# Double-buffered expert accumulator in PSUM, with the residual add of a finished token tile moved later in the next tile's chunk loop and the mixer bank ring cut from six to four

A Trainium2 kernel in raw Bass, reviewed for correctness before it was run.

## The reference

~~~python
import jax, jax.numpy as jnp
from jax import lax
import numpy as np
D_MODEL = 1024
BATCH = 1
SEQ = 512
DEPTH = 2
EPS = 1e-6
HEAD_DIM = 64
MIX_WIDTH = D_MODEL
N_GROUPS = 4
GROUP_WIDTH = MIX_WIDTH // N_GROUPS
POOL_WINDOWS = (2, 4, 8, 16)
POOL_GROUP = GROUP_WIDTH // len(POOL_WINDOWS)
SWA_Q_HEADS = GROUP_WIDTH // HEAD_DIM
SWA_KV_HEADS = 2
SWA_GQA = SWA_Q_HEADS // SWA_KV_HEADS
SWA_WINDOW = 128
SWA_BLOCK = SWA_WINDOW
CONV_WIDTH = 3
DIFF_HEADS = GROUP_WIDTH // HEAD_DIM
DIFF_QK_DIM = HEAD_DIM // 2
DIFF_V_DIM = HEAD_DIM
Q_BLOCK = 128
SPLITS = (GROUP_WIDTH,
          SWA_Q_HEADS * HEAD_DIM, SWA_KV_HEADS * HEAD_DIM, SWA_KV_HEADS * HEAD_DIM,
          GROUP_WIDTH, GROUP_WIDTH, GROUP_WIDTH,
          DIFF_HEADS * 2 * DIFF_QK_DIM, DIFF_HEADS * 2 * DIFF_QK_DIM, DIFF_HEADS * DIFF_V_DIM)
IN_PROJ_WIDTH = sum(SPLITS)
PEER_HEADS = 8
PEER_KEYS = 128
PEER_EXPERTS = PEER_KEYS * PEER_KEYS
PEER_QUERY_DIM = 256
PEER_HALF = PEER_QUERY_DIM // 2
PEER_TOPK = 16
PEER_TOKEN_BLOCK = 128
kernel_name = "hymba_pool_swa_conv_diff_peer"
def rms_norm(x, g):
    xf = x.astype(jnp.float32)
    y = xf * lax.rsqrt(jnp.mean(xf * xf, axis=-1, keepdims=True) + EPS)
    return (y * g.astype(jnp.float32)).astype(x.dtype)
def head_norm(y, g):
    b, s, w = y.shape
    nh = w // HEAD_DIM
    return rms_norm(y.reshape(b, s, nh, HEAD_DIM), g.reshape(nh, HEAD_DIM)).reshape(b, s, w)
def split_cols(z, sizes):
    out, off = [], 0
    for n in sizes:
        out.append(z[..., off:off + n])
        off += n
    return out
def alibi_slopes(n):
    return jnp.exp2(-8.0 * jnp.arange(1, n + 1, dtype=jnp.float32) / n)
def pool_mixer(p, w_pool):
    b, s, _ = p.shape
    pf = p.astype(jnp.float32).reshape(b, s, len(POOL_WINDOWS), POOL_GROUP)
    cs = jnp.cumsum(pf, axis=1)
    t = jnp.arange(s)
    pooled = []
    for gi, w in enumerate(POOL_WINDOWS):
        c = cs[:, :, gi]
        lagged = jnp.pad(c, ((0, 0), (w, 0), (0, 0)))[:, :s]
        cnt = jnp.minimum(t + 1, w).astype(jnp.float32)[None, :, None]
        pooled.append((c - lagged) / cnt)
    d = (jnp.stack(pooled, axis=2) - pf).astype(p.dtype)
    return jnp.einsum('bsgc,gcd->bsgd', d, w_pool).reshape(b, s, GROUP_WIDTH)
def swa_sink_attention(q, k, v, qn_g, kn_g, sinks, slopes):
    b, s, _ = q.shape
    nb = s // SWA_BLOCK
    q = rms_norm(q.reshape(b, s, SWA_KV_HEADS, SWA_GQA, HEAD_DIM), qn_g)
    k = rms_norm(k.reshape(b, s, SWA_KV_HEADS, HEAD_DIM), kn_g)
    v = v.reshape(b, s, SWA_KV_HEADS, HEAD_DIM)
    qb = q.reshape(b, nb, SWA_BLOCK, SWA_KV_HEADS, SWA_GQA, HEAD_DIM)
    def banded(a):
        ap = jnp.pad(a, ((0, 0), (SWA_BLOCK, 0), (0, 0), (0, 0)))
        blk = ap.reshape(b, nb + 1, SWA_BLOCK, SWA_KV_HEADS, HEAD_DIM)
        return jnp.concatenate([blk[:, :-1], blk[:, 1:]], axis=2)
    kb, vb = banded(k), banded(v)
    sc = jnp.einsum('bnqhgd,bnkhd->bhgnqk', qb, kb).astype(jnp.float32) * (HEAD_DIM ** -0.5)
    i = jnp.arange(SWA_BLOCK)[:, None]
    j = jnp.arange(2 * SWA_BLOCK)[None, :]
    dist = i + SWA_BLOCK - j
    kpos = jnp.arange(nb)[:, None, None] * SWA_BLOCK - SWA_BLOCK + j
    valid = (dist >= 0) & (dist < SWA_WINDOW) & (kpos >= 0)
    m_h = slopes.reshape(SWA_KV_HEADS, SWA_GQA)[None, :, :, None, None, None]
    sc = sc - m_h * dist.astype(jnp.float32)
    sc = jnp.where(valid[None, None, None], sc, -jnp.inf)
    sink = sinks.astype(jnp.float32).reshape(SWA_KV_HEADS, SWA_GQA)[None, :, :, None, None, None]
    mx = jnp.maximum(jnp.max(sc, axis=-1, keepdims=True), sink)
    e = jnp.exp(sc - mx)
    pr = e / (jnp.sum(e, axis=-1, keepdims=True) + jnp.exp(sink - mx))
    o = jnp.einsum('bhgnqk,bnkhd->bnqhgd', pr.astype(v.dtype), vb)
    return o.reshape(b, s, SWA_Q_HEADS * HEAD_DIM)
def short_conv_mixer(h, gate_b, gate_c, conv_w):
    z = gate_c * h
    y = lax.conv_general_dilated(z, conv_w[:, None, :].astype(z.dtype), window_strides=(1,),
                                 padding=[(CONV_WIDTH - 1, 0)],
                                 dimension_numbers=('NWC', 'WIO', 'NWC'),
                                 feature_group_count=GROUP_WIDTH)
    return gate_b * y
def diff_attention(q, k, v, qn_g, kn_g, lam, slopes):
    b, s, _ = q.shape
    nb = s // Q_BLOCK
    q = rms_norm(q.reshape(b, s, DIFF_HEADS, 2, DIFF_QK_DIM), qn_g)
    k = rms_norm(k.reshape(b, s, DIFF_HEADS, 2, DIFF_QK_DIM), kn_g)
    v = v.reshape(b, s, DIFF_HEADS, DIFF_V_DIM)
    qb = jnp.moveaxis(q.reshape(b, nb, Q_BLOCK, DIFF_HEADS, 2, DIFF_QK_DIM), 1, 0)
    kpos = jnp.arange(s)
    m_h = slopes[None, :, None, None, None]
    def block(args):
        qi, n = args
        qpos = n * Q_BLOCK + jnp.arange(Q_BLOCK)
        sc = jnp.einsum('bqhmd,bkhmd->bhmqk', qi, k).astype(jnp.float32) * (DIFF_QK_DIM ** -0.5)
        dist = qpos[:, None] - kpos[None, :]
        sc = sc - m_h * dist.astype(jnp.float32)
        sc = jnp.where(dist >= 0, sc, -jnp.inf)
        a = jax.nn.softmax(sc, axis=-1)
        w = a[:, :, 0] - lam * a[:, :, 1]
        return jnp.einsum('bhqk,bkhd->bqhd', w.astype(v.dtype), v)
    o = lax.map(block, (qb, jnp.arange(nb)))
    return jnp.moveaxis(o, 0, 1).reshape(b, s, DIFF_HEADS * DIFF_V_DIM)
def peer_ffn(xn, w_query, sub_keys, peer_u, peer_v):
    b, s, d = xn.shape
    t = b * s
    xt = xn.reshape(t, d)
    q = (xt @ w_query).reshape(t, PEER_HEADS, 2, PEER_HALF)
    sk = jnp.einsum('thcd,ckd->thck', q, sub_keys).astype(jnp.float32)
    top_s, top_i = lax.top_k(sk, PEER_TOPK)
    cand_s = top_s[:, :, 0, :, None] + top_s[:, :, 1, None, :]
    cand_i = top_i[:, :, 0, :, None] * PEER_KEYS + top_i[:, :, 1, None, :]
    cand_s = cand_s.reshape(t, PEER_HEADS, PEER_TOPK * PEER_TOPK)
    cand_i = cand_i.reshape(t, PEER_HEADS, PEER_TOPK * PEER_TOPK)
    best_s, best_pos = lax.top_k(cand_s, PEER_TOPK)
    idx = jnp.take_along_axis(cand_i, best_pos, axis=-1)
    gate = jax.nn.softmax(best_s, axis=-1)
    nblk = t // PEER_TOKEN_BLOCK
    def block(args):
        xb, ib, gb = args
        h = jnp.einsum('thkd,td->thk', peer_u[ib], xb).astype(jnp.float32)
        a = (gb * jax.nn.gelu(h, approximate=False)).astype(xb.dtype)
        return jnp.einsum('thk,thkd->td', a, peer_v[ib])
    out = lax.map(block, (xt.reshape(nblk, PEER_TOKEN_BLOCK, d),
                          idx.reshape(nblk, PEER_TOKEN_BLOCK, PEER_HEADS, PEER_TOPK),
                          gate.reshape(nblk, PEER_TOKEN_BLOCK, PEER_HEADS, PEER_TOPK)))
    return out.reshape(b, s, d).astype(xn.dtype)
def hybrid_layer(x, layer_idx, norm1_g, w_in, w_pool, swa_q_norm, swa_k_norm, swa_sinks, conv_w,
                 diff_q_norm, diff_k_norm, lam_q1, lam_k1, lam_q2, lam_k2, out_norm_g, w_out,
                 norm2_g, w_query, sub_keys, peer_u, peer_v):
    slopes = alibi_slopes(SWA_Q_HEADS + DIFF_HEADS)
    lam_init = 0.8 - 0.6 * float(np.exp(-0.3 * layer_idx))
    lam = (jnp.exp(jnp.sum(lam_q1.astype(jnp.float32) * lam_k1.astype(jnp.float32)))
           - jnp.exp(jnp.sum(lam_q2.astype(jnp.float32) * lam_k2.astype(jnp.float32))) + lam_init)
    xn = rms_norm(x, norm1_g)
    z = xn @ w_in
    p_a, q_b, k_b, v_b, h_c, b_c, c_c, q_d, k_d, v_d = split_cols(z, SPLITS)
    y_a = pool_mixer(p_a, w_pool)
    y_b = swa_sink_attention(q_b, k_b, v_b, swa_q_norm, swa_k_norm, swa_sinks, slopes[:SWA_Q_HEADS])
    y_c = short_conv_mixer(h_c, b_c, c_c, conv_w)
    y_d = diff_attention(q_d, k_d, v_d, diff_q_norm, diff_k_norm, lam, slopes[SWA_Q_HEADS:])
    g_a, g_b, g_c, g_d = split_cols(out_norm_g, (GROUP_WIDTH,) * N_GROUPS)
    y = jnp.concatenate([head_norm(y_a, g_a), head_norm(y_b, g_b), head_norm(y_c, g_c),
                         head_norm(y_d, g_d) * (1.0 - lam_init)], axis=-1)
    x = x + y @ w_out
    x = x + peer_ffn(rms_norm(x, norm2_g), w_query, sub_keys, peer_u, peer_v)
    return x
def setup_inputs(seed: int = 0) -> dict:
    key = jax.random.key(seed)
    ks = jax.random.split(key, 24)
    nrm = lambda k, shape, scale: jax.random.normal(k, shape, jnp.float32) * scale
    gain = lambda k, shape: 1.0 + 0.02 * jax.random.normal(k, shape, jnp.float32)
    L = DEPTH
    return {
        "x": nrm(ks[0], (BATCH, SEQ, D_MODEL), 1.0),
        "norm1_g": gain(ks[1], (L, D_MODEL)),
        "w_in": nrm(ks[2], (L, D_MODEL, IN_PROJ_WIDTH), D_MODEL ** -0.5),
        "w_pool": nrm(ks[3], (L, len(POOL_WINDOWS), POOL_GROUP, POOL_GROUP), POOL_GROUP ** -0.5),
        "swa_q_norm": gain(ks[4], (L, HEAD_DIM)),
        "swa_k_norm": gain(ks[5], (L, HEAD_DIM)),
        "swa_sinks": nrm(ks[6], (L, SWA_Q_HEADS), 1.0),
        "conv_w": nrm(ks[7], (L, CONV_WIDTH, GROUP_WIDTH), CONV_WIDTH ** -0.5),
        "diff_q_norm": gain(ks[8], (L, DIFF_QK_DIM)),
        "diff_k_norm": gain(ks[9], (L, DIFF_QK_DIM)),
        "lam_q1": nrm(ks[10], (L, DIFF_QK_DIM), 0.1),
        "lam_k1": nrm(ks[11], (L, DIFF_QK_DIM), 0.1),
        "lam_q2": nrm(ks[12], (L, DIFF_QK_DIM), 0.1),
        "lam_k2": nrm(ks[13], (L, DIFF_QK_DIM), 0.1),
        "out_norm_g": gain(ks[14], (L, MIX_WIDTH)),
        "w_out": nrm(ks[15], (L, MIX_WIDTH, D_MODEL), MIX_WIDTH ** -0.5),
        "norm2_g": gain(ks[16], (L, D_MODEL)),
        "w_query": nrm(ks[17], (L, D_MODEL, PEER_HEADS * PEER_QUERY_DIM), D_MODEL ** -0.5),
        "sub_keys": nrm(ks[18], (L, 2, PEER_KEYS, PEER_HALF), PEER_HALF ** -0.5),
        "peer_u": nrm(ks[19], (L, PEER_EXPERTS, D_MODEL), D_MODEL ** -0.5),
        "peer_v": nrm(ks[20], (L, PEER_EXPERTS, D_MODEL), PEER_HEADS ** -0.5),
    }
def reference(x, norm1_g, w_in, w_pool, swa_q_norm, swa_k_norm, swa_sinks, conv_w, diff_q_norm,
              diff_k_norm, lam_q1, lam_k1, lam_q2, lam_k2, out_norm_g, w_out, norm2_g, w_query,
              sub_keys, peer_u, peer_v):
    for l in range(DEPTH):
        x = hybrid_layer(x, l, norm1_g[l], w_in[l], w_pool[l], swa_q_norm[l], swa_k_norm[l],
                         swa_sinks[l], conv_w[l], diff_q_norm[l], diff_k_norm[l], lam_q1[l],
                         lam_k1[l], lam_q2[l], lam_k2[l], out_norm_g[l], w_out[l], norm2_g[l],
                         w_query[l], sub_keys[l], peer_u[l], peer_v[l])
    return x
_drawn_inputs = setup_inputs
def setup_inputs(seed=0):
    import zlib
    import numpy as np
    out = dict(_drawn_inputs(seed))
    spreads = {}
    factors = {'swa_q_norm': 2.946,
     'swa_k_norm': 2.768,
     'swa_sinks': 8.0,
     'diff_q_norm': 2.854,
     'diff_k_norm': 2.723}
    for name, (base, spread) in spreads.items():
        noise = np.random.default_rng([zlib.crc32(name.encode()), seed]).standard_normal(out[name].shape)
        drawn = base * np.exp(spread * noise) if base else spread * noise
        out[name] = __import__('jax').numpy.asarray(drawn.astype(out[name].dtype))
    for name, factor in factors.items():
        out[name] = (out[name] * factor).astype(out[name].dtype)
    return out
~~~

## The kernel before

This version passed the check below.

Parts that the change does not touch are left out, as marked.

~~~python
import math
from contextlib import ExitStack
from itertools import chain as chain_of
import numpy as np
import concourse.bass as bass
from concourse import mybir
DEPTH, SEQ, DM = 2, 512, 1024
P = 128
HALF = 256
TT = HALF // P
NBLK = 2 * DEPTH
KD = DM // P
EPS = 1e-6
PAD = 16
HEADS, TOPK, NKEYS = 8, 16, 128
CH = 4
CHUNKS = HEADS * TT * TOPK // CH
SLOTS = 9
NDIAG = 4
WS = 4
BIG = 3.0e38
MASK = -1.0e30
ZQB, ZKB, ZQD, ZKD = (0, 1), 2, (3, 4), (5, 6)
NORMED = 7
ZP, ZH, ZG, ZC = (7, 8), (9, 12), (10, 13), (11, 14)
NZ = 15
NV = 3
AHEAD = (4, 2)
MEANS_AT, CONV_AT = (2, 4), (6, 8)
POOL_AT = 9
WBLOCKS = NZ + NV + 8 + 16
ITEMS = 16
YORDER = (4, 5, 0, 1, 2, 3, 6, 7)
SP_G1, SP_G2, SP_OG, SP_QKG, SP_CONV, SP_SINK, SP_LAM = 0, 8, 16, 24, 31, 37, 41
SP_N = SP_LAM + 128
CC_ID, CC_O64, CC_O32, CC_DB, CC_DD, CC_IOTA, CC_INVW, CC_CORR, CC_SLI, CC_EPS, CC_ID64 = (
    0, 128, 256, 384, 640, 1152, 1168, 1170, 1202, 1206, 1207)
QUAD = 64
CC_N = CC_ID64 + QUAD
# ... lines 40 to 43 left out
def layout_jobs(half):
    jobs = [(("xT", t, h), "dve", None) for t in range(TT) for h in range(2)]
    for i in range(NORMED + NV):
        jobs.append((("z", i), "act", i) if i < NORMED else (("v", i - NORMED), "act", i))
        if 0 < i <= NORMED:
            jobs.append((("n", i - 1), "act", None))
    scores = lambda a: [(("s", a, k), "dve", None) for k in range(1 if a < 8 else 2)]
    ahead = AHEAD[half]
    for a in range(ahead):
        jobs += scores(a)
    for a in range(ITEMS + 1):
        if a < ITEMS:
            jobs.append((("t", a), "act", None))
            if a + ahead < ITEMS:
                jobs += scores(a + ahead)
        if a:
            jobs.append((("o", a - 1), "act", None))
        if a < NZ - NORMED:
            jobs.append((("z", NORMED + a), "act", NV + NORMED + a))
        if a == POOL_AT:
            jobs += [(("pool", j), "act", None) for j in range(2)]
        if a > POOL_AT:
            jobs.append((("y", a - POOL_AT - 1), "act", None))
    jobs += [(("y", i), "act", None) for i in range(ITEMS - POOL_AT, 8)]
    jobs += [(("out", i), "dve", NZ + NV + i) for i in range(8)]
    jobs += [(("x2T", t, h), "dve", None) for t in range(TT) for h in range(2)]
    for i in range(16):
        jobs.append((("q", i), "act", NZ + NV + 8 + i))
        if i % 2:
            jobs.append((("sk", 0, i // 2), "act", None))
    jobs += [(("sk", 1, h), "act", None) for h in range(HEADS)]
    return jobs
JOBS = [layout_jobs(half) for half in range(2)]
NJOBS = len(JOBS[0])
JOB_AT = [{name: n for n, (name, _, _) in enumerate(jobs)} for jobs in JOBS]
JOB_BY = {name: by for name, by, _ in JOBS[0]}
JOBS_OF = {by: sum(b == by for _, b, _ in JOBS[0]) for by in ("act", "dve")}
JOB_NTH = [{name: sum(b == by for _, b, _ in jobs[:n + 1]) for n, (name, by, _) in enumerate(jobs)} for jobs in JOBS]
W_JOB = {w: name for name, _, w in JOBS[0] if w is not None}
BANKS = 6
def work(half):
    return ([9, 6, 6] + [8] * (NORMED + NV) + [6] + [11] * 8 + [12 if half else 10] * (ITEMS - 7)
            + [10] * (8 - ITEMS + POOL_AT) + [8] * 8 + [9, 6, 6] + [8, 8, 2] * HEADS + [3] * 4)
SLICES = len(work(0))
TAIL = 3 * (HEADS - 1) + 4
def item(a, t0):
    swa = a < 8
    t, h = t0 + a % 8 // 4, a % 4
    return swa, t, h, (max(t - 1, 0) if swa else 0)
def build(nc, x_d, wall_d, small_d, consts_d, g2b_d, late_d, uv_d, out_d):
    f32, u32 = mybir.dt.float32, mybir.dt.uint32
    ALU, ACT, AX = mybir.AluOpType, mybir.ActivationFunctionType, mybir.AxisListType.X
    ctx = ExitStack()
    with ctx:
        def sb(name, *shape, dt=f32):
            return ctx.enter_context(nc.sbuf_tensor(name, [P, *shape], dt))
        def sem(name):
            return ctx.enter_context(nc.semaphore(name))
        x = sb("x", SEQ // P, DM)
        gather = sb("gather", SLOTS, 2 * DM)
        xnT = sb("xnT", KD, HALF)
        shared = sb("shared", 16 * HALF + 512)
        zt = shared[:, 0:10 * HALF].rearrange("p (i t) -> p i t", t=HALF)
        sc = [shared[:, 10 * HALF:10 * HALF + 2048].rearrange("p (s m k) -> p s m k", s=n, m=2) for n in AHEAD]
        qT = shared[:, 0:16 * HALF].rearrange("p (i t) -> p i t", t=HALF)
        kB = sb("kB", SEQ)
        kD = sb("kD", 2, SEQ)
        vAll = sb("vAll", SEQ // P, NV * P)
        pT = sb("pT", 2, PAD + SEQ)
        cT = sb("cT", 2, PAD + SEQ)
        yT = sb("yT", 8, HALF)
        pd = yT[:, 0:2, :]
        xn = yT[:, :, :].rearrange("p i t -> p (i t)").rearrange("p (t d) -> p t d", t=TT)
        scores = sb("scores", TT, 16, NKEYS)
        w = sb("w", WS, KD, P)
        small = sb("small", DEPTH, SP_N)
        cc = sb("cc", CC_N)
        g2b = sb("g2b", DM)
        late = sb("late", 4, P)
        wpool, skt = late[:, 0:2, :], late[:, 2:4, :]
        sq = sb("sq", 2, HALF)
        sd = sb("sd", 2, HALF)
        pt_all = sb("pt", 1024)
        pt = [pt_all[:, :].rearrange("p (s k) -> p s k", s=n) for n in AHEAD]
        ss = sb("ss", 4)
        sdv = sb("sdv", 4)
        r1 = sb("r1", TT)
        r2 = sb("r2", SEQ // P)
        st = sb("st", AHEAD[0], 12)
        lam_t = sb("lam_t", DEPTH, 2, 32)
        lam_s = sb("lam_s", DEPTH, 2)
        lam_e = sb("lam_e", DEPTH, 2)
        neg_lam = sb("neg_lam", DEPTH)
        xc = sb("xc", DM)
        top_v = sb("top_v", 2, TOPK)
        top_i = sb("top_i", 2, TOPK, dt=u32)
        top_f = sb("top_f", 2, TOPK)
        scratch = sb("scratch", 768)
        hot = scratch[:, 0:512].rearrange("p (k a) -> p k a", a=TOPK)
        sc2 = scratch[:, 512:768].rearrange("p (c k) -> p c k", c=2)
        pool_sum = scratch[:, 0:2 * (PAD + HALF)].rearrange("p (i t) -> p i t", i=2)
        cand = sb("cand", TOPK, TOPK)
        cand2 = sb("cand2", TOPK, TOPK)
        best_v = sb("best_v", TOPK)
        best_p = sb("best_p", TOPK, dt=u32)
        pos_u = sb("pos_u", 2, TOPK, dt=u32)
        pos_f = sb("pos_f", 2, TOPK)
        ij = sb("ij", 2, TOPK)
        idx = sb("idx", 2, TOPK, dt=u32)
        neg_best = sb("neg_best", 1)
        gate_e = sb("gate_e", TOPK)
        gate_s = sb("gate_s", 2)
        gate = sb("gate", 2, TOPK)
        hdot = sb("hdot", 2, CH)
        gel = sb("gel", 2, CH)
        amp = sb("amp", 2, CH)
        diag = sb("diag", NDIAG, QUAD)
        bank = [ctx.enter_context(nc.psum_tensor(f"bank{i}", [P, 512], f32)) for i in range(BANKS)]
        ysum = ctx.enter_context(nc.psum_tensor("ysum", [P, DM], f32))
        s_const = sem("s_const")
        s_late = sem("s_late")
        s_g2b = sem("s_g2b")
        s_xin = [sem(f"s_xin{t}") for t in range(TT)]
        s_xrest = sem("s_xrest")
        s_w = [sem(f"s_w{i}") for i in range(WS)]
        s_ready = sem("s_ready")
        s_done = {"act": sem("s_done_act"), "dve": sem("s_done_dve")}
        s_prep = sem("s_prep")
        s_lsum = sem("s_lsum")
        s_lexp = sem("s_lexp")
        s_sd = sem("s_sd")
        s_xn = sem("s_xn")
        s_sq = sem("s_sq")
        s_nrm = sem("s_nrm")
        s_pd = sem("s_pd")
        s_cv = sem("s_cv")
        s_nb = sem("s_nb")
        s_ex = sem("s_ex")
        s_pw = sem("s_pw")
        s_g = [sem(f"s_g{i}") for i in range(SLOTS)]
        s_idx = sem("s_idx")
        s_gm = sem("s_gm")
        s_ge = sem("s_ge")
        s_h = sem("s_h")
        s_hlast = sem("s_hlast")
        s_gl = sem("s_gl")
        s_gate = sem("s_gate")
        s_a = sem("s_a")
        s_dg = sem("s_dg")
        s_yc = sem("s_yc")
        s_x = sem("s_x")
        s_chain = sem("s_chain")
        s_out = sem("s_out")
        def ready(eng, m, name):
            eng.wait_ge(s_ready, m * NJOBS + JOB_AT[m % 2][name] + 1)
# ... lines 199 to 201 left out
        def bank_of(m, name):
            return bank[(m * NJOBS + JOB_AT[m % 2][name]) % BANKS]
        ident = cc[:, CC_ID:CC_ID + P]
        ones64 = cc[:, CC_O64:CC_O64 + P]
# ... lines 206 to 208 left out
        CONSTS = 16 * 2
# ... lines 210 to 225 left out
        def interleave(m, mixer, peer, first, slices_first=False):
# ... lines 227 to 232 left out
            for c in range(CHUNKS):
                if not slices_first:
                    next(peer)
                while ran < len(slices) and spent * (CHUNKS - 2) < (c + 1) * total:
                    next(rest)
                    spent += slices[ran]
# ... lines 239 to 243 left out
            for _ in rest:
                pass
        block = ctx.enter_context(nc.Block())
        @block.sync
        def _(sp):
# ... lines 249 to 264 left out
            for n in range(WS, NBLK * WBLOCKS):
                load_w(n)
                m, b = divmod(n, WBLOCKS)
                if m and m % 2 == 0 and b == WS:
                    ready(sp, m - 1, ("sk", 1, HEADS - 1))
                    sp.dma_start(late[:, :, :], late_d[m // 2]).then_inc(s_late, 16)
                if m and m % 2 == 0 and b == NZ + NV + 12:
                    sp.wait_ge(s_h, (m - 1) * CHUNKS + CHUNKS // 2 + 1)
                    sp.dma_start(g2b[:, :], g2b_d[m // 2]).then_inc(s_g2b, 16)
            first = SEQ // P * (DEPTH - 1)
            for t in range(SEQ // P):
                sp.wait_ge(s_x, first + t + 1)
                sp.dma_start(out_d[t * P:(t + 1) * P, :], x[:, t, :]).then_inc(s_out, 16)
            sp.wait_ge(s_out, 16 * (SEQ // P))
        @block.gpsimd
        def _(pool):
            for m in range(NBLK):
                for head in range(TT * HEADS):
                    g = m * TT * HEADS + head
                    pool.wait_ge(s_idx, g + 1)
                    for k in range(TOPK):
                        n = g * TOPK + k
                        if n >= SLOTS:
# ... lines 288 to 291 left out
                        ).then_inc(s_g[n % SLOTS], 16)
        def mixer_pe(pe, m):
            layer, half = divmod(m, 2)
            t0 = half * TT
# ... lines 296 to 301 left out
            def weights(b):
                n = m * WBLOCKS + b
                pe.wait_ge(s_w[n % WS], 16 * (n // WS + 1))
                return w[:, n % WS, :, :]
            def transposes(kind, which):
                yield
                for t in range(TT):
                    pe.wait_ge(s_xn, 4 * m + which + t + 1)
                    for h in range(2):
                        ps = start((kind, t, h))
                        for k in range(4):
                            d = 4 * h + k
                            mm = nc.tensor.transpose(ps[:, k * P:(k + 1) * P], xn[:, t, d * P:(d + 1) * P], ident)
                        mm.then_inc(s_ready, 1)
                    yield
            def project(name, b):
                wt = weights(b)
                ps = start(name)
                for d in range(KD):
                    mm = nc.tensor.matmul(ps[:, 0:HALF], wt[:, d, :], xnT[:, d, :], start=d == 0, stop=d == KD - 1)
                mm.then_inc(s_ready, 1)
            if m == 0:
                pe.wait_ge(s_const, CONSTS)
            yield from transposes("xT", 0)
            done(pe, m, ("xT", TT - 1, 1))
            for i in range(NORMED + NV):
                if i < NORMED:
                    project(("z", i), i)
                else:
                    wt = weights(i)
                    ps = start(("v", i - NORMED))
                    for t in range(TT):
                        for d in range(KD):
                            mm = nc.tensor.matmul(ps[:, t * P:(t + 1) * P], xnT[:, d, t * P:(t + 1) * P], wt[:, d, :],
                                                  start=d == 0, stop=d == KD - 1)
                    mm.then_inc(s_ready, 1)
                if 0 < i <= NORMED:
                    ps = start(("n", i - 1))
                    pe.wait_ge(s_sq, 15 * m + i)
                    nc.tensor.matmul(ps[:, 0:HALF], ones64 if i - 1 <= ZKB else ones32, sq[:, (15 * m + i - 1) % 2, :],
                                     start=True, stop=True).then_inc(s_ready, 1)
                yield
            ahead = AHEAD[half]
            at, ptb = sc[half], pt[half]
            def sum_squares(n):
                ps = start(("y", n))
                pe.wait_ge(s_sq, 15 * m + NORMED + n + 1)
                nc.tensor.matmul(ps[:, 0:HALF], ones64, sq[:, (15 * m + NORMED + n) % 2, :], start=True, stop=True)\
                    .then_inc(s_ready, 1)
            def attn_scores(a):
                swa, t, h, k0 = item(a, t0)
                tq, keys = (t - t0) * P, slice(k0 * P, (t + 1) * P)
                for mp in range(1 if swa else 2):
# ... lines 355 to 358 left out
                    else:
                        row = 64 * (h % 2) + 32 * mp
                        rows = slice(row, row + 32)
                        q, k = zt[rows, 2 + h // 2, tq:tq + P], kD[rows, h // 2, keys]
                    nc.tensor.matmul(ps[:, 0:(t + 1 - k0) * P], q, k, start=True, stop=True).then_inc(s_ready, 1)
            pe.wait_ge(s_nrm, 15 * m + NORMED)
            for a in range(ahead):
                attn_scores(a)
            yield
            for a in range(ITEMS + 1):
                if a < ITEMS:
                    swa, t, h, k0 = item(a, t0)
                    ps = start(("t", a))
                    pe.wait_ge(s_pw, ITEMS * m + a + 1)
                    for b in range(t + 1 - k0):
                        mm = nc.tensor.transpose(ps[:, b * P:(b + 1) * P], at[:, a % ahead, 0, b * P:(b + 1) * P], ident)
                    mm.then_inc(s_ready, 1)
                    if a + ahead < ITEMS:
                        attn_scores(a + ahead)
                if a:
                    swa, t, h, k0 = item(a - 1, t0)
                    ps = start(("o", a - 1))
                    done(pe, m, ("t", a - 1))
                    col = (h // 2) * 64 if swa else P + h * 64
                    rows = slice(64 * (h % 2), 64 * (h % 2) + 64)
                    n = t + 1 - k0
                    for b in range(n):
                        mm = nc.tensor.matmul(ps[rows, 0:P], vAll[:, k0 + b, col:col + 64],
                                              ptb[:, (a - 1) % ahead, b * P:(b + 1) * P], start=b == 0, stop=b == n - 1)
                    mm.then_inc(s_ready, 1)
                if a < NZ - NORMED:
                    project(("z", NORMED + a), NV + NORMED + a)
                if a == POOL_AT:
                    pe.wait_ge(s_late, 16 * (layer + 1))
                    for j in range(2):
                        ps = start(("pool", j))
                        pe.wait_ge(s_pd, 2 * m + j + 1)
                        nc.tensor.matmul(ps[:, 0:HALF], wpool[:, j, :], pd[:, j, :], start=True, stop=True)\
                            .then_inc(s_ready, 1)
                if a > POOL_AT:
                    sum_squares(a - POOL_AT - 1)
                yield
            for n in range(ITEMS - POOL_AT, 8):
                sum_squares(n)
                yield
            pe.wait_ge(s_nrm, 15 * m + 13)
            for i in range(8):
                wt = weights(NZ + NV + i)
                ps = start(("out", i))
                for t in range(TT):
                    for n, c in enumerate(YORDER):
                        if i == t == 0 and n == 6:
                            pe.wait_ge(s_nrm, 15 * m + 15)
                        mm = nc.tensor.matmul(ps[:, t * P:(t + 1) * P], yT[:, c, t * P:(t + 1) * P], wt[:, c, :],
                                              start=n == 0, stop=n == 7)
                mm.then_inc(s_ready, 1)
                yield
            yield from transposes("x2T", 2)
            done(pe, m, ("x2T", TT - 1, 1))
            def key_scores(t, h):
                ps = start(("sk", t, h))
                done(pe, m, ("q", 2 * h + 1))
                for k in range(2):
                    hc = 2 * h + k
                    mm = nc.tensor.matmul(ps[:, k * P:(k + 1) * P], qT[:, hc, t * P:(t + 1) * P],
                                          skt[:, k, :], start=True, stop=True)
                mm.then_inc(s_ready, 1)
            for i in range(16):
                project(("q", i), NZ + NV + 8 + i)
                yield
                if i % 2:
                    key_scores(0, i // 2)
                    yield
            for h in range(HEADS):
                key_scores(1, h)
                if h % 2:
                    yield
        def chunk_pe(pe, c):
            for j in range(CH):
                n = c * CH + j
                k = n % (HEADS * TOPK)
                if k == 0 and n:
                    pe.wait_ge(s_x, n // (HEADS * TOPK))
                pe.wait_ge(s_dg, n + 1)
                for hf in range(2):
                    for q in range(2):
                        toks, outs = (slice(QUAD * i, QUAD * (i + 1)) for i in (q, hf))
                        mm = nc.tensor.matmul(ysum[outs, q * 512:(q + 1) * 512], diag[toks, n % NDIAG, :],
                                              gather[toks, n % SLOTS, DM + hf * 512:DM + (hf + 1) * 512],
                                              start=k == 0, stop=k == HEADS * TOPK - 1)
                mm.then_inc(s_yc, 1)
        def peer_pe(pe, m):
            for c in range(CHUNKS):
                chunk_pe(pe, m * CHUNKS + c)
                yield
        @block.tensor
        def _(pe):
            first = head_start(mixer_pe(pe, 0))
            for m in range(NBLK):
                interleave(m, lambda n: mixer_pe(pe, n), peer_pe(pe, m), first, slices_first=True)
        def mixer_act(act, m):
            layer, half = divmod(m, 2)
            t0 = half * TT
            mean = 1.0 / DM
            def x_rms(which):
                for t in range(TT):
                    if m == 0 and which == 0:
                        act.wait_ge(s_xin[t], 16)
                    nc.scalar.activation(xn[:, t, :], x[:, t0 + t, :], ACT.Square, accum_out=ss[:, which + t:which + t + 1])\
                        .then_inc(s_actc, 1)
                    actc[0] += 1
                    act.wait_ge(s_actc, actc[0])
                    nc.scalar.activation(sdv[:, which + t:which + t + 1], ss[:, which + t:which + t + 1], ACT.Sqrt,
                                         bias=eps, scale=mean).then_inc(s_sd, 1)
                for _ in range(TT + 1):
                    yield
            def square(n, src):
                nn = 15 * m + n
                if nn >= 2:
                    pm, pn = divmod(nn - 2, 15)
                    ready(act, pm, ("n", pn) if pn < NORMED else ("y", pn - NORMED))
                nc.scalar.activation(sq[:, nn % 2, :], src, ACT.Square).then_inc(s_sq, 1)
            def root(name, n, width):
                nn = 15 * m + n
# ... lines 483 to 494 left out
            elif layer:
                act.wait_ge(s_x, 2 * m - 2)
            if m:
                ready(act, m - 1, ("x2T", TT - 1, 1))
# ... lines 499 to 537 left out
            for a in range(ITEMS + 1):
                if a < ITEMS:
                    swa, t, h, k0 = item(a, t0)
                    cols = (t + 1 - k0) * P
                    if half == 0 and a + ahead - 1 < ITEMS:
                        attn_exp(a + ahead - 1)
                    ready(act, m, ("t", a))
# ... lines 545 to 559 left out
                if a >= POOL_AT:
                    square_y(a - POOL_AT)
                if half and a + ahead < ITEMS:
                    attn_exp(a + ahead)
                yield
# ... lines 565 to 573 left out
            def key_scores(t, h):
                if m:
                    act.wait_ge(s_idx, TT * HEADS * (m - 1) + HEADS * t + h + 1)
                empty(("sk", t, h), scores[:, t, 2 * h:2 * h + 2, :],
                      bank_of(m, ("sk", t, h))[:, 0:2 * NKEYS].rearrange("p (c k) -> p c k", c=2))
# ... lines 579 to 592 left out
        def last_diagonals(act, c):
            for j in range(CH):
# ... lines 595 to 600 left out
                act.wait_ge(s_a, n + 1)
                act.wait_ge(s_yc, n - NDIAG + 1)
                nc.scalar.activation(diag[:, n % NDIAG, :], ident64, ACT.Copy, scale=amp[:, c % 2, j:j + 1]).then_inc(s_dg, 1)
        def diagonals(act, c):
            act.wait_ge(s_h, c + 1)
# ... lines 606 to 613 left out
            for j in range(CH):
                n = c * CH + j
                act.wait_ge(s_a, n + 1)
                if n >= NDIAG:
                    act.wait_ge(s_yc, n - NDIAG + 1)
                nc.scalar.activation(diag[:, n % NDIAG, :], ident64, ACT.Copy, scale=amp[:, c % 2, j:j + 1]).then_inc(s_dg, 1)
        def peer_act(act, m):
            for c in range(CHUNKS):
# ... lines 622 to 641 left out
        V = nc.vector
# ... lines 643 to 647 left out
        def mixer_dve(dve, m):
# ... lines 649 to 675 left out
            elif layer:
                dve.wait_ge(s_x, 2 * m - 2)
            yield from normalise_x(0, "xT", SP_G1, [r1[:, t:t + 1] for t in range(TT)])
            for i in range(NORMED + NV):
# ... lines 680 to 702 left out
            def attn_weights(a):
# ... lines 704 to 711 left out
                else:
# ... lines 713 to 715 left out
                    V.scalar_tensor_tensor(at[:, s, 0, 0:cols], at[:, s, 1, 0:cols], st[:, s, 10:11],
                                           at[:, s, 0, 0:cols], ALU.mult, ALU.add).then_inc(s_pw, 1)
            c0 = half * HALF
            def pool_tile(j):
                done(dve, m, ("z", ZP[j]))
                src = pT[:, j, c0:c0 + PAD + HALF]
                for lv in range(2 + 2 * j):
# ... lines 723 to 725 left out
                    chain(dve, V.tensor_tensor(dst[:, lo:PAD + HALF], src[:, lo:PAD + HALF],
                                               src[:, lo - sh:PAD + HALF - sh], ALU.add))
                    src = dst
                    part = lv - 2 * j
                    if part < 0:
                        continue
                    rows = slice(64 * part, 64 * part + 64)
                    if half == 0:
                        chain(dve, V.tensor_tensor(pd[rows, j, 0:PAD], dst[rows, PAD:2 * PAD],
# ... lines 735 to 739 left out
                    e = V.scalar_tensor_tensor(pd[rows, j, first:HALF], dst[rows, PAD + first:PAD + HALF],
                                               cc[rows, CC_INVW + j:CC_INVW + j + 1],
                                               pT[rows, j, PAD + c0 + first:PAD + c0 + HALF], ALU.mult, ALU.subtract)
                    if part:
                        e.then_inc(s_pd, 1)
                        dve.wait_ge(s_pd, 2 * m + j + 1)
                    else:
                        chain(dve, e)
            def conv_tile(j):
                done(dve, m, ("z", ZC[j]))
                hh, gg, cg = (z_home(z[j], half) for z in (ZH, ZG, ZC))
                yc = yT[:, 4 + j, :]
                chain(dve, V.tensor_tensor(cT[:, j, PAD + c0:PAD + c0 + HALF], cg, hh, ALU.mult))
                tap = [cT[:, j, PAD + c0 - 2 + k:PAD + c0 - 2 + k + HALF] for k in range(3)]
                wc = [zcol(layer, SP_CONV + 2 * k + j) for k in range(3)]
                chain(dve, V.tensor_scalar(yc, tap[0], wc[0], None, ALU.mult))
                chain(dve, V.scalar_tensor_tensor(yc, tap[1], wc[1], yc, ALU.mult, ALU.add))
                chain(dve, V.scalar_tensor_tensor(yc, tap[2], wc[2], yc, ALU.mult, ALU.add))
                V.tensor_tensor(yc, yc, gg, ALU.mult).then_inc(s_cv, 1)
            def normalise_y(n):
# ... lines 760 to 764 left out
            for a in range(ITEMS + 1):
                if half == 0 and a + 1 < ITEMS:
                    attn_weights(a + 1)
                if a + ahead < ITEMS:
# ... lines 769 to 772 left out
                if a in CONV_AT:
                    conv_tile(CONV_AT.index(a))
                if half and a + 1 < ITEMS:
                    attn_weights(a + 1)
                if a > POOL_AT:
# ... lines 778 to 782 left out
            for i in range(8):
                ready(dve, m, ("out", i))
                V.tensor_tensor(x[:, t0:t0 + TT, i * P:(i + 1) * P],
                                bank_of(m, ("out", i))[:, 0:HALF].rearrange("p (t c) -> p t c", t=TT),
                                x[:, t0:t0 + TT, i * P:(i + 1) * P], ALU.add).then_inc(s_done["dve"], 1)
                yield
            done(dve, m, ("out", 7))
            yield from normalise_x(2, "x2T", SP_G2, [r2[:, t0 + t:t0 + t + 1] for t in range(TT)])
            for i in range(3 * HEADS + 4):
                yield
        def top16(dve, vals, spare, tv, ti):
# ... lines 794 to 798 left out
        def route_keys(dve, m, head):
            t, h = divmod(head, HEADS)
            done(dve, m, ("sk", t, h))
            for c in range(2):
                top16(dve, scores[:, t, 2 * h + c, :], sc2[:, c, :], top_v[:, c, :], top_i[:, c, :])
            V.tensor_copy(top_f[:, :, :], top_i[:, :, :])
            chain(dve, V.tensor_tensor(cand[:, :, :], top_v[:, 0, :].unsqueeze(2).to_broadcast([P, TOPK, TOPK]),
                                       top_v[:, 1, :].unsqueeze(1).to_broadcast([P, TOPK, TOPK]), ALU.add))
        def route_experts(dve, m, head):
            g = m * TT * HEADS + head
            flat = lambda c: c[:, :, :].rearrange("p a b -> p (a b)")
            if g:
                dve.wait_ge(s_ge, g)
            top16(dve, flat(cand), flat(cand2), best_v, best_p)
            V.tensor_scalar(neg_best[:, :], best_v[:, 0:1], -1.0, None, ALU.mult).then_inc(s_gm, 1)
            V.tensor_scalar(pos_u[:, 0, :], best_p[:, :], 4, None, ALU.logical_shift_right)
            chain(dve, V.tensor_scalar(pos_u[:, 1, :], best_p[:, :], 15, None, ALU.bitwise_and))
            chain(dve, V.tensor_copy(pos_f[:, :, :], pos_u[:, :, :]))
            both = [P, 2 * TOPK, TOPK]
            chain(dve, V.tensor_tensor(
                hot[:, :, :], pos_f[:, :, :].rearrange("p c k -> p (c k)").unsqueeze(2).to_broadcast(both),
                cc[:, CC_IOTA:CC_IOTA + TOPK].unsqueeze(1).to_broadcast(both), ALU.is_equal))
            hot4 = hot[:, :, :].rearrange("p (c k) a -> p c k a", c=2)
            chain(dve, V.tensor_tensor(hot4, hot4, top_f[:, :, :].unsqueeze(2).to_broadcast([P, 2, TOPK, TOPK]), ALU.mult))
            chain(dve, V.tensor_reduce(ij[:, :, :].rearrange("p c k -> p (c k)"), hot[:, :, :], AX, ALU.add))
            V.scalar_tensor_tensor(idx[:, g % 2, :], ij[:, 0, :], float(NKEYS), ij[:, 1, :], ALU.mult, ALU.add)\
                .then_inc(s_idx, 1)
        def route_gate(dve, m, head):
            g = m * TT * HEADS + head
            dve.wait_ge(s_ge, g + 1)
            if g >= 2:
                dve.wait_ge(s_a, (g - 1) * TOPK)
            chain(dve, V.reciprocal(gate_s[:, 1:2], gate_s[:, 0:1]))
            V.tensor_scalar(gate[:, g % 2, :], gate_e[:, :], gate_s[:, 1:2], None, ALU.mult).then_inc(s_gate, 1)
        def peer_dve(dve, m):
            layer = m // 2
            def add_tile(tg):
                dve.wait_ge(s_yc, (tg + 1) * HEADS * TOPK)
                t = tg % (SEQ // P)
                for q in range(2):
                    for hf in range(2):
                        toks, outs = (slice(QUAD * i, QUAD * (i + 1)) for i in (q, hf))
                        part = x[toks, t, hf * 512:(hf + 1) * 512]
                        e = V.tensor_tensor(part, ysum[outs, q * 512:(q + 1) * 512], part, ALU.add)
                        if q == hf == 1:
                            e.then_inc(s_x, 1)
            per_tile = CHUNKS // TT
            for c in range(CHUNKS):
                cg = m * CHUNKS + c
                t = (m % 2) * TT + c // per_tile
                head = c // 4
                if c % per_tile == 0:
                    if c == 0:
                        done(dve, m, ("out", 7))
                        dve.wait_ge(s_g2b, 16 * (layer + 1))
                    chain(dve, V.scalar_tensor_tensor(xc[:, :], x[:, t, :], r2[:, t:t + 1], g2b[:, :],
                                                      ALU.mult, ALU.mult))
                if cg >= 2:
                    dve.wait_ge(s_gl, cg - 1)
                for j in range(CH):
                    n = cg * CH + j
                    dve.wait_ge(s_g[n % SLOTS], 16 * (n // SLOTS + 1))
                    e = V.tensor_tensor_reduce(out=gather[:, n % SLOTS, 0:DM], in0=gather[:, n % SLOTS, 0:DM],
                                               in1=xc[:, :], scale=1.0, scalar=0.0, op0=ALU.mult, op1=ALU.add,
                                               accum_out=hdot[:, cg % 2, j:j + 1])
                    if cg == NBLK * CHUNKS - 1:
                        e.then_inc(s_hlast, 1)
                    elif j == CH - 1:
                        e.then_inc(s_h, 1)
                if c % per_tile == 0 and cg:
                    add_tile(cg // per_tile - 1)
                nm, nh = divmod(m * TT * HEADS + head + 1, TT * HEADS)
                if nm < NBLK:
                    if c % 4 == 0:
                        route_keys(dve, nm, nh)
                    elif c % 4 == 1:
                        route_experts(dve, nm, nh)
                    elif c % 4 == 3:
                        route_gate(dve, nm, nh)
                yield
            if m == NBLK - 1:
                add_tile(m * TT + 1)
        @block.vector
        def _(dve):
            V.memset(pT[:, :, 0:PAD], 0.0).then_inc(s_prep, 1)
            V.memset(cT[:, :, 0:PAD], 0.0).then_inc(s_prep, 1)
            dve.wait_ge(s_const, CONSTS)
            for layer in range(DEPTH):
                lam = small[:, layer, SP_LAM:SP_LAM + 128].rearrange("p (a b k) -> p a b k", a=2, b=2)
                chain(dve, V.tensor_tensor(lam_t[:, layer, :, :], lam[:, :, 0, :], lam[:, :, 1, :], ALU.mult))
            V.tensor_reduce(lam_s[:, :, :], lam_t[:, :, :, :], AX, ALU.add).then_inc(s_lsum, 1)
            mixer = mixer_dve(dve, 0)
            for _ in range(3):
                next(mixer)
            for layer in range(DEPTH):
                for n, i in enumerate(ZQB + ZQD):
                    gcol = zcol(layer, SP_QKG + i)
                    chain(dve, V.tensor_tensor(gcol, gcol, cc[:, CC_SLI + n:CC_SLI + n + 1], ALU.mult))
                og = small[:, layer, SP_OG + 6:SP_OG + 8]
                chain(dve, V.tensor_scalar(og, og, 1.0 - lam_init(layer), None, ALU.mult))
            dve.wait_ge(s_lexp, 1)
            for layer in range(DEPTH):
                chain(dve, V.tensor_tensor(neg_lam[:, layer:layer + 1], lam_e[:, layer, 1:2], lam_e[:, layer, 0:1],
                                           ALU.subtract))
                chain(dve, V.tensor_scalar(neg_lam[:, layer:layer + 1], neg_lam[:, layer:layer + 1],
                                           -lam_init(layer), None, ALU.add))
            first = head_start(mixer, 3)
            route_keys(dve, 0, 0)
# ... lines 907 to 924 left out
def layout_small(i):
    out = np.zeros((P, DEPTH, SP_N), np.float32)
    for l in range(DEPTH):
# ... lines 928 to 931 left out
        for n, name in enumerate(["swa_q_norm"] * 2 + ["swa_k_norm"] + ["diff_q_norm"] * 2 + ["diff_k_norm"] * 2):
            g = i[name][l]
            s[:, SP_QKG + n] = np.tile(g, P // g.size)
# ... lines 935 to 940 left out
def layout_consts():
# ... lines 942 to 949 left out
    c[:, CC_DD:CC_DD + 512] = np.where(dist >= 0, -dist * math.sqrt(32), MASK)
    c[:, CC_IOTA:CC_IOTA + TOPK] = np.arange(TOPK)[None]
    for j in range(2):
        for part in range(2):
            win = 2 ** (2 * j + part + 1)
            rows = slice(64 * part, 64 * part + 64)
            c[rows, CC_INVW + j] = 1.0 / win
            c[rows, CC_CORR + PAD * j:CC_CORR + PAD * (j + 1)] = win / np.minimum(np.arange(PAD) + 1, win)
# ... lines 958 to 964 left out
def kernel(**inputs):
# ... lines 966 to 973 left out
    arrays = {
        "x_in": np.ascontiguousarray(i["x"].reshape(SEQ, DM)),
        "weights": layout_weights(i["w_in"], i["w_out"], i["w_query"]),
        "small_in": layout_small(i),
        "consts_in": layout_consts(),
        "g2_rows": np.ascontiguousarray(np.broadcast_to(i["norm2_g"][:, None, :], (DEPTH, P, DM))),
        "late_in": np.ascontiguousarray(np.concatenate([wp, i["sub_keys"].transpose(3, 0, 1, 2)], axis=2).swapaxes(0, 1)),
    }
# ... lines 982 to 984 left out
    aps = [nc.dram_tensor(n, a.shape, mybir.dt.from_np(a.dtype), kind="ExternalInput").ap() for n, a in arrays.items()]
    out = nc.dram_tensor("y_out", (SEQ, DM), mybir.dt.float32, kind="ExternalOutput").ap()
    build(nc, *aps[:6], aps[6:], out)
    r = run(nc, [arrays], core_ids=[0])
    return r.results[0]["y_out"].reshape(1, SEQ, DM)
~~~

## The change

The expert-output accumulator `ysum` becomes two buffers of two banks each, so TensorE can start summing the next token tile while VectorE has yet to add the previous one into `x`. VectorE now does that add two chunks into the next tile instead of right after its first chunk, so it should not stall on the last matmuls of the tile just finished. The two extra banks come from the mixer's job ring, which drops from six to four.

~~~diff
--- before.py
+++ after.py
@@ -79,9 +79,10 @@
 JOB_BY = {name: by for name, by, _ in JOBS[0]}
 JOBS_OF = {by: sum(b == by for _, b, _ in JOBS[0]) for by in ("act", "dve")}
 JOB_NTH = [{name: sum(b == by for _, b, _ in jobs[:n + 1]) for n, (name, by, _) in enumerate(jobs)} for jobs in JOBS]
 W_JOB = {w: name for name, _, w in JOBS[0] if w is not None}
-BANKS = 6
+BANKS = 4
+SUMS = 2
 def work(half):
     return ([9, 6, 6] + [8] * (NORMED + NV) + [6] + [11] * 8 + [12 if half else 10] * (ITEMS - 7)
             + [10] * (8 - ITEMS + POOL_AT) + [8] * 8 + [9, 6, 6] + [8, 8, 2] * HEADS + [3] * 4)
 SLICES = len(work(0))
@@ -158,9 +159,9 @@
         gel = sb("gel", 2, CH)
         amp = sb("amp", 2, CH)
         diag = sb("diag", NDIAG, QUAD)
         bank = [ctx.enter_context(nc.psum_tensor(f"bank{i}", [P, 512], f32)) for i in range(BANKS)]
-        ysum = ctx.enter_context(nc.psum_tensor("ysum", [P, DM], f32))
+        ysum = [ctx.enter_context(nc.psum_tensor(f"ysum{i}", [P, DM], f32)) for i in range(SUMS)]
         s_const = sem("s_const")
         s_late = sem("s_late")
         s_g2b = sem("s_g2b")
         s_xin = [sem(f"s_xin{t}") for t in range(TT)]
@@ -436,15 +437,16 @@
         def chunk_pe(pe, c):
             for j in range(CH):
                 n = c * CH + j
                 k = n % (HEADS * TOPK)
-                if k == 0 and n:
-                    pe.wait_ge(s_x, n // (HEADS * TOPK))
+                tg = n // (HEADS * TOPK)
+                if k == 0 and tg >= SUMS:
+                    pe.wait_ge(s_x, tg - SUMS + 1)
                 pe.wait_ge(s_dg, n + 1)
                 for hf in range(2):
                     for q in range(2):
                         toks, outs = (slice(QUAD * i, QUAD * (i + 1)) for i in (q, hf))
-                        mm = nc.tensor.matmul(ysum[outs, q * 512:(q + 1) * 512], diag[toks, n % NDIAG, :],
+                        mm = nc.tensor.matmul(ysum[tg % SUMS][outs, q * 512:(q + 1) * 512], diag[toks, n % NDIAG, :],
                                               gather[toks, n % SLOTS, DM + hf * 512:DM + (hf + 1) * 512],
                                               start=k == 0, stop=k == HEADS * TOPK - 1)
                 mm.then_inc(s_yc, 1)
         def peer_pe(pe, m):
@@ -838,9 +840,9 @@
                 for q in range(2):
                     for hf in range(2):
                         toks, outs = (slice(QUAD * i, QUAD * (i + 1)) for i in (q, hf))
                         part = x[toks, t, hf * 512:(hf + 1) * 512]
-                        e = V.tensor_tensor(part, ysum[outs, q * 512:(q + 1) * 512], part, ALU.add)
+                        e = V.tensor_tensor(part, ysum[tg % SUMS][outs, q * 512:(q + 1) * 512], part, ALU.add)
                         if q == hf == 1:
                             e.then_inc(s_x, 1)
             per_tile = CHUNKS // TT
             for c in range(CHUNKS):
@@ -864,9 +866,9 @@
                     if cg == NBLK * CHUNKS - 1:
                         e.then_inc(s_hlast, 1)
                     elif j == CH - 1:
                         e.then_inc(s_h, 1)
-                if c % per_tile == 0 and cg:
+                if c % per_tile == 2 and cg >= per_tile:
                     add_tile(cg // per_tile - 1)
                 nm, nh = divmod(m * TT * HEADS + head + 1, TT * HEADS)
                 if nm < NBLK:
                     if c % 4 == 0:
~~~

## The check

The check is the build for the chip, then a run in the instruction-level simulator with its race detector on. The run must end, and the outputs must be finite and agree with the reference within bounds. The ways it can end:

A. it passes
B. a data race: two accesses to the same memory (SBUF, PSUM or DRAM) that nothing orders, a PSUM bank conflict among them
C. a semaphore race: a wait that different increments can meet, or an increment or clear that is not ordered with a wait and can change what the wait sees
D. deadlock or hang: instructions wait on each other for ever, whether the build finds the cycle, the simulator stops, or the run times out
E. NaN or inf turns up in an output or on the way
F. wrong values: finite, but they differ from the reference by more than the check allows
G. a read of memory that was never written or still holds another tile's data, or an access out of bounds
H. the build refuses the kernel: no space, an operand or instruction that the hardware rules do not allow, or a check of the builder such as low-precision accumulation
I. the chip stops the program with an error

## The review, before the run

**PSUM space.** Four ring banks plus `SUMS` × two banks for `ysum` make 8. That is exactly the eight 2 KiB banks per partition listed on the Trainium skill's PSUM page. It fits.

**ysum reuse.** TensorE writes `ysum[tg % SUMS]` and VectorE reads it in `add_tile(tg)`.
- Write before read: `dve.wait_ge(s_yc, (tg + 1) * HEADS * TOPK)` covers all 128 accumulations of the tile.
- Read before overwrite: tile `tg` reuses the buffer of `tg - 2`, whose add brings `s_x` to `tg - 1`. The wait `pe.wait_ge(s_x, tg - SUMS + 1)` asks for `tg - 1`. Correct.
- `start=k == 0` opens each of the four bank/partition-half regions separately, as before. The two buffers share no bank.

**Count of adds.** `per_tile` is 32. The adds now come at c = 2 and c = 34 of each peer block, and `cg >= per_tile` skips the first one. Tiles 0 to 6 are added in the loop and tile 7 by the final `add_tile(m * TT + 1)`. That is eight increments of `s_x`, which the output waits need.

**Four-bank ring.** `bank_of` takes the job number modulo `BANKS`, and the consumers empty jobs in list order. The visible waits before emptying a job (scores, exponent, weights, transposes) depend only on earlier PE jobs. A shorter ring should therefore stall more without closing a cycle. The body of `start` is not shown, so a little doubt remains.

**x and xc.** The `xc` computation at c % 32 == 0 reads the new tile's `x`, while the delayed add touches the preceding tile. These are different slices.

**s_x as seen by the mixer.** This is the place that deserves the least trust. Mixer M of layer 1 normalises the rows finished by peer block M − 2. It opens with `dve.wait_ge(s_x, 2 * m - 2)`, and the ACT side has the same wait. `s_x` is incremented only by `add_tile`, on VectorE itself, so the increment must precede the wait in VectorE's own program order.

The order comes from `interleave`. VectorE does not appear to use `slices_first`, so each trip issues `next(peer)` and then mixer slices while `spent * (CHUNKS - 2) < (c + 1) * total`. At c = 0, `spent` is 0, so at least one slice always runs right after chunk 0.

Take peer block 1, interleaved with mixer 2:
- Peer block 0 performed only `add_tile(0)`, at c = 34, so `s_x` is 1.
- Chunk 0 of peer block 1 (cg = 64) formerly ended with `add_tile(1)`, raising `s_x` to 2. Now c = 0 performs no add.
- Slice 0 of mixer 2 then runs on VectorE: `dve.wait_ge(s_x, 2 * 2 - 2)`, that is `s_x >= 2`.
- The add that would supply the 2 is in chunk c = 2, behind this wait in the same instruction stream.

VectorE waits on itself. Nothing else raises `s_x`, so TensorE, ScalarE and the gathers drain and stop too. With the old c % 32 == 0 placement the increment came immediately before the wait, which is why that version ran.

One reading could save it. If `interleave` carried mixer m's `TAIL` slices into block m for every m, mixer m + 1 would start near chunk 15, well after c = 2. The visible code argues against that. `first` is built once by `head_start`, passed unchanged to every call, and never reassigned from a return value. `for _ in rest: pass` exhausts the mixer within the block. `sk(1, h)` sits at the end of each mixer behind an `s_idx` wait for the previous block's routing, which fits a whole mixer per block. The tail appears to belong only to m = 0.

**Numerics, shapes, dtypes.** The same operations run in the same order per tile, with no new uninitialised reads.

Chances: A 9%, B 2%, C 1%, D 84%, E 1%, F 1%, G 1%, H 1%, I 0%.

Forecast: D.

## The result

The version deadlocked.

~~~text
DeadlockException: Deadlock detected!
simulate(): machine quiescent with 5 timeline(s) still parked — deadlock:
  core 0 I-1492: parked on SemWait { wait: SyncWait { sync_type: semaphore, id: 143, ant_name: Some("s_yc"), wait_mode: sem_ge_imm, wait_value: Some(261), wait_reg: None }, receive_overhead_ns: 8 }
  core 0 I-15033: parked on SemWait { wait: SyncWait { sync_type: semaphore, id: 144, ant_name: Some("s_x"), wait_mode: sem_ge_imm, wait_value: Some(2), wait_reg: None }, receive_overhead_ns: 4 }
  core 0 I-21783: parked on SemWait { wait: SyncWait { sync_type: semaphore, id: 144, ant_name: Some("s_x"), wait_mode: sem_ge_imm, wait_value: Some(2), wait_reg: None }, receive_overhead_ns: 11 }
  core 0 I-232: parked on SemWait { wait: SyncWait { sync_type: semaphore, id: 110, ant_name: Some("s_ready"), wait_mode: sem_ge_imm, wait_value: Some(283), wait_reg: None }, receive_overhead_ns: 0 }
  core 0 I-7564: parked on SemWait { wait: SyncWait { sync_type: semaphore, id: 117, ant_name: Some("s_xn"), wait_mode: sem_ge_imm, wait_value: Some(9), wait_reg: None }, receive_overhead_ns: 12 }
  Core 0: DVE waits for an instruction of its own.
  Core 0: DVE is stuck at I-21783 (EventSemaphore, just before kernel.py:656): s_x (Sem144) is 1 and must be >= 2. DVE I-21844 (TensorTensor, kernel.py:844) would add 1, but comes 43 instructions after this wait, on the same engine; 6 more instructions would add to it.
  Core 0: ACT is stuck at I-15033 (EventSemaphore, just before kernel.py:469): s_x (Sem144) is 1 and must be >= 2. DVE I-21844 (TensorTensor, kernel.py:844) would add 1, but comes 43 instructions after I-21783, where DVE is stuck; 6 more instructions would add to it.
  Core 0: PL is stuck at I-1492 (RegisterMove, just before kernel.py:290): s_yc (Sem143) is 260 and must be >= 261. PE I-7589 (Matmult, kernel.py:448) would add 1, but comes 21 instructions after I-7564, where PE is stuck; 763 more instructions would add to it.
  Core 0: PE is stuck at I-7564 (EventSemaphore, just before kernel.py:315): s_xn (Sem117) is 8 and must be >= 9. DVE I-21786 (TensorScalarPtr, kernel.py:657) would add 1, but comes 2 instructions after I-21783, where DVE is stuck; 7 more instructions would add to it.
  Core 0: SP is stuck at I-232 (DMACopy, kernel.py:260): s_ready (Sem110) is 278 and must be >= 283. PE I-7568 (Matmult, kernel.py:315) would add 1, but comes 4 instructions after I-7564, where PE is stuck; 277 more instructions would add to it.
~~~

## The repair

A later version passed the same check. Against the failing version:

~~~diff
--- before.py
+++ after.py
@@ -76,18 +76,19 @@
 JOBS = [layout_jobs(half) for half in range(2)]
 NJOBS = len(JOBS[0])
 JOB_AT = [{name: n for n, (name, _, _) in enumerate(jobs)} for jobs in JOBS]
 JOB_BY = {name: by for name, by, _ in JOBS[0]}
 JOBS_OF = {by: sum(b == by for _, b, _ in JOBS[0]) for by in ("act", "dve")}
 JOB_NTH = [{name: sum(b == by for _, b, _ in jobs[:n + 1]) for n, (name, by, _) in enumerate(jobs)} for jobs in JOBS]
 W_JOB = {w: name for name, _, w in JOBS[0] if w is not None}
 BANKS = 4
 SUMS = 2
+ADD_AT = 2
 def work(half):
     return ([9, 6, 6] + [8] * (NORMED + NV) + [6] + [11] * 8 + [12 if half else 10] * (ITEMS - 7)
             + [10] * (8 - ITEMS + POOL_AT) + [8] * 8 + [9, 6, 6] + [8, 8, 2] * HEADS + [3] * 4)
 SLICES = len(work(0))
 TAIL = 3 * (HEADS - 1) + 4
 def item(a, t0):
     swa = a < 8
     t, h = t0 + a % 8 // 4, a % 4
     return swa, t, h, (max(t - 1, 0) if swa else 0)
@@ -225,22 +226,23 @@
                 next(mixer)
             return mixer
         def interleave(m, mixer, peer, first, slices_first=False):
             slices = work((m + 1) % 2) if m + 1 < NBLK else []
             rest = mixer(m + 1) if m + 1 < NBLK else iter(())
             if m == 0:
                 slices = [3] * 3 + work(0)[SLICES - TAIL + 3:] + slices
                 rest = chain_of(first, rest)
             ran, spent, total = 0, 0, sum(slices)
+            lead = ADD_AT + 1 if m else 0
             for c in range(CHUNKS):
                 if not slices_first:
                     next(peer)
-                while ran < len(slices) and spent * (CHUNKS - 2) < (c + 1) * total:
+                while ran < len(slices) and spent * (CHUNKS - 2 - lead) < (c + 1 - lead) * total:
                     next(rest)
                     spent += slices[ran]
                     ran += 1
                 if slices_first:
                     next(peer)
             for _ in peer:
                 pass
             for _ in rest:
                 pass
@@ -861,19 +863,19 @@
                     n = cg * CH + j
                     dve.wait_ge(s_g[n % SLOTS], 16 * (n // SLOTS + 1))
                     e = V.tensor_tensor_reduce(out=gather[:, n % SLOTS, 0:DM], in0=gather[:, n % SLOTS, 0:DM],
                                                in1=xc[:, :], scale=1.0, scalar=0.0, op0=ALU.mult, op1=ALU.add,
                                                accum_out=hdot[:, cg % 2, j:j + 1])
                     if cg == NBLK * CHUNKS - 1:
                         e.then_inc(s_hlast, 1)
                     elif j == CH - 1:
                         e.then_inc(s_h, 1)
-                if c % per_tile == 2 and cg >= per_tile:
+                if c % per_tile == ADD_AT and cg >= per_tile:
                     add_tile(cg // per_tile - 1)
                 nm, nh = divmod(m * TT * HEADS + head + 1, TT * HEADS)
                 if nm < NBLK:
                     if c % 4 == 0:
                         route_keys(dve, nm, nh)
                     elif c % 4 == 1:
                         route_experts(dve, nm, nh)
                     elif c % 4 == 3:
                         route_gate(dve, nm, nh)
~~~

## Which parts matter

Each of these was run through the same check:

- only the part of the repair at lines 85 to 85 (from `def work(half):`) of the failing version: deadlocked, as before
- the repair without its part at lines 237 to 237 (from `while ran < len(slices) and spent * (CHUNKS - 2) < (c + 1) * total:`) of the failing version: deadlocked, as before
- the repair without its part at lines 870 to 870 (from `if c % per_tile == 2 and cg >= per_tile:`) of the failing version: passed the check

## Why

**The fault.** The change moved the residual add from `c % per_tile == 0` to `c % per_tile == 2`. The schedule in `interleave` stayed as it was. In layer 1, a wait in VectorE's mixer stream depended on the add coming with chunk 0.

The counts are `CHUNKS` = 8·2·16/4 = 64 and `per_tile` = 32. `s_x` rises only in `add_tile`, on VectorE. Peer block 0 performs one add, `add_tile(0)` at c = 34, so `s_x` is 1 when peer block 1 begins beside mixer 2.

VectorE's stream for block 1 then runs in this code order:
1. Chunk c = 0 (cg = 64). It no longer contains an add.
2. The slices of trip 0. `spent` is 0, so `spent * (CHUNKS - 2) < (c + 1) * total` holds. `work(0)` sums to 536. After the first slice 9·62 = 558 is not below 536, so exactly one slice runs. It opens with `dve.wait_ge(s_x, 2 * m - 2)`, which for m = 2 asks for 2. This is I-21783.
3. Chunk c = 1 and its slices, then chunk c = 2, whose `add_tile(1)` would make `s_x` 2. Its last add is I-21844, which "comes 43 instructions after this wait, on the same engine".

The wait comes first and the only supplier comes later in the same in-order stream: "DVE waits for an instruction of its own." Before the change, `add_tile(1)` belonged to step 1.

**The other engines follow.**
- TensorE takes slices first. In trip 0 its mixer slice stops at the opening `yield` of `transposes`. Chunk 64 then raises `s_yc` to 2·128 + 4 = 260. The next slice waits for `s_xn` ≥ 4·2 + 0 + 0 + 1 = 9, and `s_xn` is 8.
- GpSimd wants `s_yc` ≥ 261 and has 260.
- ScalarE opens mixer 2 with the same wait, `s_x` ≥ 2.
- SP wants `s_ready` 283. The value 278 is 2·`NJOBS` (139 each), so no job of mixer 2 has run.

`s_yc` is already past the 256 that `add_tile(1)` needs. TensorE's sums were therefore ready, and only VectorE's program order held the add back. By the same count, mixer 3 would meet the fault again: block 2 would reach `s_x >= 4` with `s_x` at 3 (not run).

**The repair.** For m > 0, `lead` is 3 and the loop tests `spent * (CHUNKS - 2 - lead) < (c + 1 - lead) * total`. At c = 0, 1 and 2 the right side is negative, negative and zero, so no slice runs. The first slice comes at c = 3, after the add in chunk 2, and `s_x` is 2 before VectorE's wait. Subtracting `lead` on the left as well still lets the mixer finish two chunks before the end. For m = 0, `lead` is 0: mixer 1 is in layer 0 and does not take the `elif layer` wait.

The `while` line is decisive: without it the run deadlocked. It needs `lead`, and `lead` needs `ADD_AT`; the constant alone deadlocked. Writing `ADD_AT` in place of 2 in `peer_dve` changes nothing, and the check passes without that part.

This is a cure. The waits on `s_x` are untouched, and those of the mixers still protect the rows of `x`; in VectorE's stream the increment now precedes its wait. `BANKS = 4`, `SUMS = 2` and the double-buffered `ysum` play no part in VectorE's wait on its own later add, and the repaired version keeps them and passes.

**Not settled.** The runs do not show whether a shorter lead would do, or whether putting the add back at chunk 0 with four banks would pass (not run). They show nothing about speed.

## On a chip

It would hang on a chip too: VectorE would wait for a semaphore value that only a later instruction of its own stream supplies, and the other engines would stop behind it. This rests on the code's order, on the Trainium skill's architecture page, by which each engine runs its own instruction stream and synchronises only through semaphores, and on its page on debugging hangs, which names unsatisfiable semaphore waits as a cause. No chip run is shown.

## The review in hindsight

The review was right in letter and in cause. The deciding step was to treat `s_x` as a semaphore that VectorE both raises and waits on, and so to ask for program order, not for a count over the whole run. It then fixed the order with numbers: "At c = 0, `spent` is 0, so at least one slice always runs right after chunk 0", with `s_x` at 1 and the wait asking for 2. The tool printed those values.

It had first found that the total of eight adds still matched the waits on the outputs. It did not let that total close the question.

It also tested the reading that could have saved the version, namely tail slices carried into every block. It rejected that from the single `head_start` call, `for _ in rest: pass` and the place of the `sk(1, h)` jobs. The repair's context, where only `if m == 0` prepends tail slices, confirms it.

One small inaccuracy does not touch the verdict. In the old placement the increment did not come "immediately before the wait", because `route_keys` of chunk 0 stood between them.

## What to carry to other kernels

When an operation that raises a semaphore is moved later in an engine's stream, list every wait on that semaphore, beginning with those on the same engine. Place each wait on that engine and its supplying increment in the engine's code order, starting with the first trip where it matters; matching totals do not show that the increment comes first. Where generators are interleaved by a pacing formula, evaluate the formula for the first few trips, because the formula decides that order. If the moved operation is to stay late, any consumer that would come before it in the same stream must start later too, as the repair's `lead` makes it.
